# A change to a kernel

A Trainium2 kernel in raw Bass. Each change is traced through the code before it is run; then its result is given, and at the end why.

## The inputs

From the reference program:

~~~python
D_MODEL = 1024
BATCH = 1
SEQ = 512
DEPTH = 1
HEAD_DIM = 64
SCALE = HEAD_DIM ** -0.5
EPS = 1e-6
NEG = -1e30
DIL_PAIRS = ((128, 1), (512, 4), (2048, 16))
N_DIL_GROUPS = len(DIL_PAIRS)
HEADS_A = 8
WIDTH_A = N_DIL_GROUPS * HEADS_A * HEAD_DIM
OUT_A = HEADS_A * HEAD_DIM
ROT_DIM_A = HEAD_DIM // 4
THETA_PARTIAL = 500000.0
HEADS_B_Q = 8
HEADS_B_KV = 2
WIDTH_B_Q = HEADS_B_Q * HEAD_DIM
WIDTH_B_KV = HEADS_B_KV * HEAD_DIM
OUT_B = WIDTH_B_Q
Q_BLOCK = 128
GRID_W = 64
THETA_AXIAL = 10000.0
N_BRANCHES = 2
IN_COLS = 3 * WIDTH_A + WIDTH_B_Q + 2 * WIDTH_B_KV + N_BRANCHES * D_MODEL
N_EXPERTS = 32
TOP_K = 4
D_FF = 1024
SWIGLU_LIMIT = 7.0
SWIGLU_ALPHA = 1.702
EXPERT_BLOCK = 128
DEPTH_2 = 2
CHUNK = 64
NEG_INF = -1e30
N_BRANCH = 3
BR_WIDTH = 512
SGU_BLOCK = 128
SGU_GROUPS = 8
SGU_GROUP_DIM = BR_WIDTH // SGU_GROUPS
MLA_HEADS = 8
MLA_NOPE = 64
MLA_ROPE = 32
MLA_V = 64
MLA_QK = MLA_NOPE + MLA_ROPE
MLA_Q_RANK = 256
MLA_KV_RANK = 128
ROPE_BASE = 10000.0
def setup_inputs(seed=0):
    out = dict(first_inputs(seed))
    for name, value in second_inputs(seed + 1).items():
        if name != "x":
            out[name + "_2"] = value
    return out
def setup_inputs(seed=0):
    import zlib
    import numpy as np
    out = dict(_drawn_inputs(seed))
    spreads = {}
    factors = {'b_gate': 6.055,
     'kn_a': 4.745,
     'qn_b': 3.036,
     'b_gate_up': 3.193,
     'b_down': 3.562,
     'sgu_ln_b_2': 5.314,
     'mla_q_norm_g_2': 5.081,
     'mla_kv_norm_g_2': 3.425}
    for name, (base, spread) in spreads.items():
        noise = np.random.default_rng([zlib.crc32(name.encode()), seed]).standard_normal(out[name].shape)
        drawn = base * np.exp(spread * noise) if base else spread * noise
        out[name] = __import__('jax').numpy.asarray(drawn.astype(out[name].dtype))
    for name, factor in factors.items():
        out[name] = (out[name] * factor).astype(out[name].dtype)
    return out
~~~

## The kernel

This version passes the check below. Parts that the changes do not touch are left out, as marked.

~~~python
from contextlib import ExitStack
import numpy as np
import concourse.bass as bass
from concourse import mybir
P = 128
S = 512
TT = S // P
D = 1024
E = 64
EPS = 1e-6
NEG = -1e30
ATT_SCALE = E ** -0.5
DILATIONS = ((128, 1), (512, 4), (2048, 16))
GRID_W = 64
NE, TOPK = 32, 4
# ... lines 16 to 21 left out
MLA_SCALE = 96 ** -0.5
# ... lines 23 to 66 left out
        ("steps", np.tile(np.arange(LPE) * BS, (P, 1))),
# ... lines 68 to 70 left out
    def of(self, name):
        return self.get(name, 0)
    def step(self, by, times=1):
# ... lines 74 to 80 left out
def build(nc, A, out):
    ctx = ExitStack()
    with ctx:
        consts = constant_parts()
        AR = ctx.enter_context(nc.sbuf_tensor("arena", [P, 53200], F32))
        PS = ctx.enter_context(nc.psum_tensor("banks", [P, 8, 512], F32))
        H2D = nc.dram_tensor("h2_rows", [S, D], F32, kind="Internal").ap()
        YD = nc.dram_tensor("expert_rows", [S * TOPK, D], F32, kind="Internal").ap()
        X, HT, W, CON = 0, 4096, 8192, 12288
# ... lines 90 to 100 left out
        SC = off
        PTS = SC + 3072
        QST = PTS + 1536
        SM = QST + 1536
        GROW = SM + 1024
        BIG = GROW + 1536
        LB = BIG + 6144
        POST = MASKA
        def v(o, n, p=P, p0=0):
            return AR[p0:p0 + p, o:o + n]
        def v2(o, a, b, p=P, p0=0):
            return AR[p0:p0 + p, o:o + a * b].rearrange("p (a b) -> p a b", a=a)
# ... lines 113 to 118 left out
        hT = v2(HT, 8, S)
        Wh = [v2(W, 4, 512), v2(W + 2048, 4, 512)]
        names = ("ident_in x0_in x1_in x2_in x3_in x_nat x_done post_in gains_in const_in mask_in grow_in norm_sq norm_ms norm_sd norm_h tr tr_free "
                 "w0_in w1_in w0_free wb0_in wb1_in mm ev qk_sq qk_ms qk_sd qk_ready "
                 "biased qk sm p_rdy normed pt_rdy pt_free pv o_done "
                 "gb_in sig_in sig_out applied "
                 "h2_out logit_mm top_rdy top_exp sel_rdy pos_mm addr_rdy listed gathered gmat_rdy table_rdy "
                 "slot_in ch0 ch1 ch2 ch3 ch4 ch5 ch6 ch7 ch8 ch9 ch10 ch11 ch_free xt xt_free gu_rdy gu_out act_g sig_g act_rdy rows_out "
                 "y_rdy rsc_rdy tok_rdy scattered all_out bdown_in comb0 comb1 comb2 comb3 gt_rdy bias_added fin_mm x_out "
# ... lines 128 to 137 stand in the diff
            return count + BASE
        def apart(eng, count):
            if not isinstance(count, int):
                eng.sem_inc(SEM["seen"])
        V, AC, G, PE = nc.vector, nc.scalar, nc.gpsimd, nc.tensor
# ... lines 143 to 150 left out
        def sp_after(sp, c):
            for other in ("pe", "act", "dve", "pool"):
                sp.wait_ge(SEM[other + "_done"], c.of("fence"))
                apart(sp, c.of("fence"))
        class Stage:
            def __init__(self, counts, sp=None, pe=None, act=None, dve=None, pool=None, lead=None, fenced=True):
                self.counts = counts
                self.fenced = fenced
                self.lead = lead
                self.of_sp, self.of_pe, self.of_act, self.of_dve, self.of_pool = sp, pe, act, dve, pool
            def done(self, c):
                c.step(self.counts)
            def sp(self, sp, c):
                if self.fenced:
                    c["fence"] = c.of("fence") + 1
                if self.of_sp:
                    self.of_sp(sp, c)
                self.done(c)
            def pe(self, pe, c):
                if self.fenced:
                    fence("pe", pe, c)
                if self.of_pe:
                    self.of_pe(pe, c)
                self.done(c)
            def act(self, act, c):
                if self.fenced:
                    fence("act", act, c)
                if self.of_act:
                    self.of_act(act, c)
                self.done(c)
            def dve(self, dve, c):
                if self.fenced:
                    fence("dve", dve, c)
                if self.of_dve:
                    self.of_dve(dve, c)
                self.done(c)
            def pool(self, pool, c):
                if self.fenced:
                    fence("pool", pool, c)
                if self.of_pool:
                    self.of_pool(pool, c)
                self.done(c)
# ... lines 193 to 202 left out
        def tr_out(eng, who, c, k, dst, cnt, m=P):
            eng.wait_ge(SEM["tr"], up(c.of("tr") + k + 1))
            apart(eng, c.of("tr") + k + 1)
            src = PS[0:m, 4 + k % 4, 0:cnt * P].rearrange("p (a t) -> p a t", a=cnt)
# ... lines 207 to 212 left out
        def dense_sp(sp, c, k, src, plain=0, quartered=0, done=None):
            D_, F = c.of("D") + plain, c.of("F") + quartered
            M = c.of("M") + (plain if done is None else done)
            for h in range(2):
                dst, s_ = src(h)
                if h == 0:
                    sp.wait_ge(SEM["w0_free"], up(D_))
                    sp.wait_ge(SEM["mixed_w"], up(4 * F - 1))
                    sp.wait_ge(SEM["part_mm"], up(7 * F - 6))
                else:
                    sp.wait_ge(SEM["mm"], up(4 * M))
                    sp.wait_ge(SEM["mixed_w"], up(4 * F))
                    sp.wait_ge(SEM["part_mm"], up(7 * F - 2))
                sp.dma_start(dst, s_).then_inc(SEM["w0_in" if h == 0 else "w1_in"], 16)
        def dense_pe(pe, c, k, lhsT, kt, ncols, before=None, moving=None, early=None):
# ... lines 228 to 269 left out
            def part(self, i, w):
                return v2(self.parts[i], 2, w)
# ... lines 272 to 276 left out
            def mix(self, dve, c, f, n=512, some=(0, 1, 2, 3)):
                L, F, w = c.of("L") + f, c.of("F") + f, n // 2
                for i in some:
                    name, x, y, last_use = (("T1", "B12", "B11", 3), ("T2", "B22", "T1", 4),
                                            ("T3", "B22", "B12", 6), ("T4", "B21", "T2", 7))[i]
                    dve.wait_ge(SEM["w0_in" if i == 0 else "w1_in"], 16 * L + 16)
                    dve.wait_ge(SEM["part_mm"], up(7 * (F - 1) + last_use))
                    V.tensor_tensor(self.b(name, w), self.b(x, w), self.b(y, w), ALU.subtract).then_inc(SEM["mixed_w"], 1)
                    V.drain()
# ... lines 286 to 326 left out
            def act(self, act, c, k, f, i, n=512, across=False):
                T, F, w = c.of("T") + k, c.of("F") + f, 256 if across else n // 2
                bank, after, read = ((0, 1, 3), (2, 3, 1), (0, 4, 2), (0, 6, 0))[i]
                act.wait_ge(SEM["part_mm"], up(7 * F + after))
                act.wait_ge(SEM["ev"], up(4 * T - read))
                AC.activation(v(self.parts[i], 2 * w), PS[:, bank, 0:2 * w], ACT.Copy).then_inc(SEM["part_out"], 1)
            def dve(self, dve, c, k, f, i, dst, n=512, across=False):
                F, w = c.of("F") + f, 256 if across else n // 2
                row, col = ((0, 0), (0, 1), (1, 1), (1, 0))[i]
                if across:
                    row, col = col, row
                to = dst[:, 2 * row:2 * row + 2, w * col:w * col + w]
                def of(bank):
                    return PS[:, bank, 0:2 * w].rearrange("p (t x) -> p t x", t=2)
                bank, after, put = ((1, 2, 1), (2, 5, 3), (None, 6, 4), (3, 7, 4))[i]
                dve.wait_ge(SEM["part_mm"], up(7 * F + after))
                dve.wait_ge(SEM["part_out"], up(4 * F + put))
                one = self.part(1, w) if bank is None else of(bank)
                V.tensor_tensor(to, one, self.part((0, 2, 3, 3)[i], w), ALU.add).then_inc(SEM["ev"], 1)
        def unit(c, k, tt):
            return 4 * (c.of("T") + k) + tt + 1
# ... lines 348 to 362 left out
            def lead(self, sp, c):
                sp.dma_start(v(GROW, D), self.gain(c).partition_broadcast(P)).then_inc(SEM["grow_in"], 16)
# ... lines 365 to 416 left out
        def rotate(dst, src, tc, ts, nh, nb, half, paired=False):
# ... lines 418 to 544 left out
        QKC = {"tr": 4, "T": 1, "F": 1, "L": 1, "qk_sq": 4, "qk_ms": 4, "qk_sd": 4, "qk_ready": 4, "tile": 1}
        PARTS2 = [GAINS, MASKA + 1024, GROW + 1024, CO["ropeB_c"]]
        Q1 = Quarters([OA + 1024 * i for i in range(4)], VA, [VA + 4096 + 512 * i for i in range(4)], 0)
        def constants():
            def sp_(sp, c):
# ... lines 550 to 558 left out
        def project_first():
            first, inner = qk_tile(0, cfgA, None), qk_tile(0, cfgA, cfgA)
            qb, kb = qk_tile(6, cfgQB, cfgA, 256), qk_tile(7, cfgKB, cfgQB, 0)
            def qk_program(who):
                def run(eng, c):
# ... lines 564 to 575 left out
                    if who == "pe":
# ... lines 577 to 583 left out
                        for i in range(3):
                            dense_pe(eng, c.inside(8, {"F": 1}), 8 + i, lambda kk, tt: hT[:, kk, tt * P:(tt + 1) * P], 8, 512,
                                     None if i else turn_keys, early=None if i else turn_queries)
# ... lines 587 to 595 left out
                    if who == "dve":
                        eng.wait_ge(SEM["mask_in"], 16)
                return run
            def lead(sp, c):
                dense_sp(sp, c, 0, lambda h: rows(w_in, 8, h, 0, 512))
            def sp_(sp, c):
                sp.wait_ge(SEM["norm_h"], up(4))
                sp.dma_start(x3, A["x"][0].rearrange("(t p) d -> p t d", p=P)).then_inc(SEM["x_nat"], 16)
# ... lines 604 to 609 left out
            counts = {k: 8 * n for k, n in QKC.items()}
# ... lines 611 to 613 left out
        def attention(a):
            wide = a.get("wide")
            units = 4 * TT
            room = WIDE if wide else S
# ... lines 618 to 624 stand in the diff
                return a["turn"][u % 2]
            def score_bank(u, s):
                return 2 * s if wide else 2 * (u % 2) + s
            def stat(o, u, s, n=1):
                return v(SM + 128 + 8 * o + 2 * (u % 4) + s, n)
            def pe_(pe, c):
                def scores(u):
# ... lines 632 to 638 left out
                    last.then_inc(SEM["qk"], 1)
                def turn(u):
                    nt = tiles_of[u % TT]
                    pe.wait_ge(SEM["normed"], up(c.of("u") + u + 1))
                    for k in range(groups_of[u % TT]):
                        g = first_group[u] + k
                        pe.wait_ge(SEM["pt_free"], up(c.of("g") + g - 1))
                        for q in range(4 * k, min(2 * nt, 4 * k + 4)):
# ... lines 647 to 661 stand in the diff
                scores(1)
# ... lines 663 to 669 stand in the diff
            def act_(act, c):
                def exp(u):
                    act.wait_ge(SEM["sm"], up(c.of("u") + u + 1))
# ... lines 673 to 676 left out
                def copy(u):
                    nt = tiles_of[u % TT]
                    act.wait_ge(SEM["pv"], up(c.of("u") + u - 1))
                    for k in range(groups_of[u % TT]):
# ... lines 681 to 683 left out
                        AC.activation(v(turn_at(u) + 512 * k, n), PS[:, 4 + (c.of("g") + g) % 2, 0:n], ACT.Copy).then_inc(
# ... lines 685 to 687 left out
                for u in range(units):
                    copy(u)
                    if u + 2 < units:
                        exp(u + 2)
            def dve_(dve, c):
# ... lines 693 to 699 stand in the diff
                    for s in range(2):
                        b = score_bank(u, s)
                        sc = PS[:, b:b + 2].rearrange("p a b -> p (a b)")[:, 0:w]
                        V.tensor_tensor_reduce(out=v(prob(u, s), w), in0=sc, in1=a["mask"](p, s, i), scale=1.0,
                                               scalar=-3e38, op0=ALU.add, op1=ALU.max, accum_out=stat(2, u, s))
                    V.drain()
                    V.tensor_scalar(stat(0, u, 0, 2), stat(2, u, 0, 2), -a["scale"], None, ALU.mult).then_inc(SEM["sm"], 1)
                def norm(u):
# ... lines 708 to 712 left out
                        pr = v(prob(u, s), w)
                        last = V.tensor_scalar(pr, pr, stat(3, u, s), None, ALU.mult)
# ... lines 715 to 731 stand in the diff
            maskb = v(MASKA, MW // 2).bitcast(BF16)
            def in_token_order(o, src):
                return V.tensor_copy(v(o, S).rearrange("p (u r) -> p r u", r=4), src.rearrange("p (r u) -> p r u", r=4))
# ... lines 735 to 749 left out
            def value(p, s, i, q):
# ... lines 751 to 761 left out
        def transpose_stage(items):
            def units():
# ... lines 764 to 773 left out
            def pe_(pe, c):
                for k, tt, q, src, dst in units():
                    tr_pe(pe, c, k, [src[:, tt, (4 * q + a) * P:(4 * q + a + 1) * P] for a in range(4)])
            def dve_(dve, c):
                for k, tt, q, src, dst in units():
                    if k % 2 == 1:
                        dve.wait_ge(SEM["tr_free"], up(c.of("tr") + k))
                        apart(dve, c.of("tr") + k)
                        tr_out(dve, "dve", c, k, place(dst, q, tt), 4)
            def act2(act, c):
                for k, tt, q, src, dst in units():
                    if k % 2 == 0:
                        act.wait_ge(SEM["tr_free"], up(c.of("tr") + k))
# ... lines 787 to 812 stand in the diff
                return d4[:, :, tt * P:(tt + 1) * P]
# ... lines 814 to 821 stand in the diff
                        if h == 0:
                            pe.wait_ge(SEM["ev"], up(4 * T + tt - 3))
# ... lines 824 to 830 stand in the diff
            def pe_(pe, c0):
                def ahead(tt):
                    return lambda: turn(pe, c0, 0, tt)
                for n in range(0, 2):
# ... lines 835 to 863 stand in the diff
                    tr_out(act, "act", c0, 4 + tt, place(1, tt), 4)
            def dve_(dve, c0):
                if nbr == 2:
                    Q(c0).mix(dve, c0, 0, some=(0, 1))
                    Q(c0).sums_dve(dve)
                    Q(c0).mix(dve, c0, 0, some=(2, 3))
                else:
                    Q(c0).mix(dve, c0, 0)
                dve.wait_ge(SEM["gb_in"], 16 * c0.of("gb") + 16)
                for n in range(0, 2):
# ... lines 874 to 911 stand in the diff
            def sp_(sp, c0):
                dense_sp(sp, c0, 1, lambda h: rows(w_out(c0), 8, h, 512, 512), plain=1)
            def pe_(pe, c0):
                def copied(tt):
                    pe.wait_ge(SEM["tr_free"], up(c0.of("tr")))
                for n in range(0, 2):
                    if n == 0:
                        pe.wait_ge(SEM["tr_free"], up(c0.of("tr") - 4))
                    dense_pe(pe, c0.inside(n, {"T": 1, "L": 1}), 0, lambda kk, tt: mT[:, kk, tt * P:(tt + 1) * P], 8, 512,
                             None if n else copied, early=None if n else lambda tt: turn_last(pe, c0, tt))
            return lead, sp_, pe_
        def out_stage(mT, turn_last, w_out):
            lead, sp0, pe0 = out_products(mT, turn_last, w_out)
            def sp_(sp, c):
                sp0(sp, c)
                sp.wait_ge(SEM["mm"], up(made(c, 1, TT - 1)))
                for q in range(2, 12):
                    sp.dma_start(v(BIG + CH * q, CH), A["w_experts"][0, q]).then_inc(SEM[f"ch{q}"], 16)
                sp.wait_ge(SEM["norm_h"], up(c.of("norm_h") + 4))
                sp.dma_start(H2D.rearrange("(t p) d -> p t d", p=P), norm_ffn.hb(c)).then_inc(SEM["h2_out"], 16)
                sp.wait_ge(SEM["h2_out"], 16)
            def dve_(dve, c0):
# ... lines 934 to 938 left out
                        V.tensor_tensor(xs, xs, PS[:, tt], ALU.add).then_inc(SEM["ev"], 1)
# ... lines 940 to 942 left out
            def act_(act, c):
# ... lines 944 to 949 left out
            def pe_(pe, c):
                pe0(pe, c)
                def logits(tt):
                    pe.wait_ge(SEM["tr_free"], up(c.of("tr") + 2 * tt + 2))
                    for k in range(8):
                        last = PE.matmul(PS[:, tt, 0:NE], hT[:, k, tt * P:(tt + 1) * P],
                                         v2(WR, 8, NE)[:, k], start=(k == 0), stop=(k == 7))
                    last.then_inc(SEM["logit_mm"], 1)
# ... lines 958 to 988 left out
        def router_stage():
# ... lines 990 to 992 left out
            NOM = R + 1952
# ... lines 994 to 1005 left out
            def lead(sp, c):
                sp.dma_start(v2(WR, 8, NE), A["w_router"].rearrange("(k p) e -> p k e", p=P)).then_inc(SEM["slot_in"], 16)
                sp.dma_start(brow, A["b_router"].partition_broadcast(P)).then_inc(SEM["slot_in"], 16)
                sp.dma_start(v(BT, 512), A["b_gate_up_T"]).then_inc(SEM["slot_in"], 16)
                sp.dma_start(v(BD, D, NE), A["b_down"]).then_inc(SEM["bdown_in"], 16)
# ... lines 1011 to 1167 left out
        def part(q, k):
            return 4 * (q // 2) + 2 * (k // 4) + q % 2
# ... lines 1170 to 1435 left out
        YA, YB, YC = BIG, BIG + 2048, BIG + 4096
        def wl(name):
            return lambda c: A[name][bass.ds(c.of("layer"), 1)].rearrange("o a b -> (o a) b")
        w2 = wl("w_in_2")
        def q2(c):
            return Quarters([LB + 17258 + 1024 * i for i in range(4)], LB + 13162, PARTS2, 2 + c.of("layer"))
        def fast_hT(k0, cols, across=(), normed=False):
            def lead(sp, c):
                dense_sp(sp, c, k0, lambda h: rows(w2(c), 8, h, *cols[0]))
            def sp_(sp, c, some=None):
                for k in some or range(1, len(cols)):
                    dense_sp(sp, c, k0 + k, lambda h: rows(w2(c), 8, h, *cols[k]), quartered=k)
            def pe_(pe, c):
                for k, (c0, n) in enumerate(cols):
                    q2(c).pe(pe, c, k, k, n, k in across, norm_pre.turn_ahead(pe, norm_pre.back(c)) if normed and k == 0 else {})
            def act_(act, c, k, *parts):
                for i in parts:
                    q2(c).act(act, c, k, k, i, cols[k][1], k in across)
            def dve_(dve, c, k, dst, *parts):
                for i in parts:
                    q2(c).dve(dve, c, k, k, i, dst, cols[k][1], k in across)
                    if i == 3 and k + 1 < len(cols):
                        q2(c).mix(dve, c, k + 1, cols[k + 1][1])
            return lead, sp_, pe_, act_, dve_
# ... lines 1460 to 1552 left out
        QM, KV, DN, CQT, MQT, MKT = (LB + o for o in (0, 3072, 10240, 11904, 8192, 12288))
        CKVT, LROW = YC + 1536, CO["zeros"]
        def latent_stages():
# ... lines 1556 to 1618 left out
            def pe_(pe, c):
# ... lines 1620 to 1625 left out
            latents = Stage({"T": 2, "F": 2, "L": 2, "tr": 4}, sp=sp_, act=act_, dve=dve_, pe=pe_, lead=lead, fenced=False)
# ... lines 1627 to 1645 left out
            def act2(act, c):
                layer = c.of("layer")
                for n in range(4):
                    for tt in range(TT):
                        act.wait_ge(SEM["raised_mm"], up(raised_unit(layer, n, tt)))
                        if n < 2:
                            src = PS[:, tt, 0:384].rearrange("p (h e) -> p h e", h=4)
# ... lines 1653 to 1664 left out
            raised = Stage({}, pe=pe2, act=act2, dve=dve2, fenced=False)
            def heads():
# ... lines 1667 to 1675 left out
            def copy3(who, par):
                def run(eng, c):
                    for k, tt, hq, src, dst in heads():
                        if k % 2 == par:
                            eng.wait_ge(SEM["tr_free"], up(c.of("tr") + k))
# ... lines 1681 to 1683 left out
            turned = Stage({"tr": 16}, pe=pe3, act=copy3("act", 0), dve=copy3("dve", 1))
            def W_(i):
                return P * (i + 1)
# ... lines 1687 to 1726 stand in the diff
                return v(SC + 5120 + 256 * s, 256)
            def bias_at(p, s):
                return SC + 3072 + 1024 * (p % 2) + 512 * s
            def biases(pool, c0, pairs=(2, 3)):
                for p in pairs:
                    if p > 1:
                        pool.wait_ge(SEM["sm"], up(c0.of("u") + 4 * (p - 1)))
                    for s in range(2):
                        pool.wait_ge(SEM[f"bias_rows{s}"], 16 * (c0.of("biased") + p) + 16)
# ... lines 1736 to 1741 left out
                    G.drain().then_inc(SEM["biased"], 1)
            def rows_of(sp, c0, pairs=(2, 3)):
                for p in pairs:
                    if p:
                        sp.wait_ge(SEM["biased"], up(c0.of("biased") + p))
                    for s in range(2):
                        src = A["rel_rows"][c0.of("layer") * 8 + 2 * p + s]
                        sp.dma_start(raw(s), src).then_inc(SEM[f"bias_rows{s}"], 16)
# ... lines 1750 to 1756 stand in the diff
                "mask": lambda p, s, i: v(bias_at(p, s) + S - W_(i), W_(i))})
        def out_post_stage(mT, turn_last, w_out, YO):
            lead, products_sp, pe_ = out_products(mT, turn_last, w_out)
# ... lines 1760 to 1762 left out
            def sp_(sp, c):
                products_sp(sp, c)
            def act_(act, c):
                more = c.of("layer") == 0
                for n in range(2):
                    for tt in range(TT):
                        act.wait_ge(SEM["mm"], up(made(c, n, tt)))
                        AC.activation(v(YO + 4096 + 2048 * n + 512 * tt, 512), PS[:, tt], ACT.Square,
                                      accum_out=sq[:, 4 * n + tt:4 * n + tt + 1]).then_inc(SEM["post_sq"], 1)
                        if n:
                            act.wait_ge(SEM["post_ms"], up(c.of("post_ms") + tt + 1))
                            AC.activation(st[:, tt:tt + 1], st[:, tt:tt + 1], ACT.Sqrt).then_inc(SEM["post_sd"], 1)
# ... lines 1775 to 1781 left out
            def dve_(dve, c):
                more = c.of("layer") == 0
                dve.wait_ge(SEM["post_in"], 16 * c.of("layer") + 16)
                for n in range(2):
                    for tt in range(TT):
                        s_ = st[:, tt:tt + 1]
                        dve.wait_ge(SEM["post_sq"], up(c.of("post_sq") + 4 * n + tt + 1))
                        if n:
                            V.tensor_tensor(s_, sq[:, tt:tt + 1], sq[:, 4 + tt:5 + tt], ALU.add)
                            V.drain()
                            V.tensor_scalar(s_, s_, 1.0 / D, EPS, ALU.mult, ALU.add).then_inc(SEM["post_ms"], 1)
                        V.tensor_tensor(yo[:, tt, n * 512:(n + 1) * 512], PS[:, tt], v(POST + 512 * n, 512), ALU.mult).then_inc(SEM["ev"], 1)
                        if n:
# ... lines 1795 to 1797 left out
                            V.scalar_tensor_tensor(x3[:, tt], yo[:, tt], s_, x3[:, tt], ALU.mult, ALU.add).then_inc(SEM["x_done"], 1)
# ... lines 1799 to 1803 left out
        norm_mix = Norm(lambda c: A["norm_mix_g"], lambda c: BIG, lambda act, c, tt: act.wait_ge(SEM[f"x{tt}_in"], 16))
        norm_ffn = Norm(lambda c: A["norm_ffn_g"], lambda c: BIG, lambda act, c, tt: act.wait_ge(SEM["ev"], up(unit(c, 1, tt))))
        norm_pre = Norm(lambda c: A["pre_g_2"][bass.ds(c.of("grow") - 2, 1)].rearrange("o w -> (o w)"),
                        lambda c: BIG,
                        lambda act, c, tt: act.wait_ge(SEM["x_done"], up(4 * (c.of("grow") - 2) + tt + 1)))
# ... lines 1809 to 1815 stand in the diff
        out_1 = out_stage(mT, turn_last_1, lambda c: A["w_out"])
        route = router_stage()
        experts = expert_stage()
        combine = combine_stage()
        gating = sgu_stage()
        latents, raised, turn_latent, latent_attention = latent_stages()
# ... lines 1822 to 1830 stand in the diff
        for st in (gating, latents, raised, turn_latent, latent_attention, heads_2,
                   chunk_attention, turn_2, merge_2, out_2):
            for k, n in st.counts.items():
                per_layer[k] = per_layer.get(k, 0) + n
# ... lines 1835 to 1837 left out
        def _(sp):
# ... lines 1839 to 1855 left out
            for layer in range(0, 2):
                cl = c.inside(layer, per_layer)
                gating.sp(sp, cl)
                latents.lead(sp, cl)
                latents.sp(sp, cl)
                raised.sp(sp, cl)
                heads_2.lead(sp, cl)
# ... lines 1863 to 1869 stand in the diff
                out_2.lead(sp, cl)
                out_2.sp(sp, cl)
                if layer == 0:
                    gating.lead(sp, c.inside(1, per_layer))
# ... lines 1874 to 1876 left out
        def _(pe):
# ... lines 1878 to 1903 left out
        def _(act):
# ... lines 1905 to 1930 left out
        def _(dve):
# ... lines 1932 to 2014 left out
    A = {k: nc.dram_tensor(f"in_{k}", a.shape, mybir.dt.from_np(a.dtype), kind="ExternalInput").ap() for k, a in m.items()}
# ... lines 2016 to 2019 left out
~~~

## The check

Each version is built for the chip and then run in the instruction-level simulator with its race detector on. The run must end, and the outputs must be finite and agree with the reference within bounds. A version can fail by a data race, a semaphore race, a deadlock, NaN or inf, wrong values, a read of memory that it has not written, or a refusal by the build. The simulator fills memory that was never written with NaN and refuses most reads of bytes that still belong to an earlier tile.

## Change 1, to the kernel above

~~~diff
--- before.py
+++ after.py
@@ -128,10 +128,11 @@
                  "column_rdy gt_mm row_mm ws_in ws_rdy sgu_mm sgu_seen mla_in raised_mm raised_ev sgu_in ln_sd lat_ms lat_sd lat_rdy "
                  "bias_rows0 bias_rows1 seen post_sq post_ms post_sd "
                  "part_mm part_out mixed_w mixed_h v_sum lat_sq z_sig "
+                 "fill_w fill_mm z_out "
                  "pe_done act_done dve_done pool_done").split()
         SEM = {n: ctx.enter_context(nc.semaphore(n)) for n in names}
         BASE = 16
-        FROM_ZERO = set("ident_in mla_in x0_in x1_in x2_in x3_in x_nat post_in gains_in const_in mask_in grow_in w0_in w1_in wb0_in wb1_in h2_out gb_in gathered slot_in ch0 ch1 ch2 "
+        FROM_ZERO = set("fill_w ident_in mla_in x0_in x1_in x2_in x3_in x_nat post_in gains_in const_in mask_in grow_in w0_in w1_in wb0_in wb1_in h2_out gb_in gathered slot_in ch0 ch1 ch2 "
                         "ch3 ch4 ch5 ch6 ch7 ch8 ch9 ch10 ch11 scattered bdown_in comb0 comb1 comb2 comb3 x_out ws_in bias_rows0 "
                         "bias_rows1 seen pe_done act_done dve_done pool_done".split())
         def up(count):
@@ -618,7 +619,19 @@
             tiles_of = [a["W"](i) // P for i in range(TT)]
             groups_of = [-(-2 * nt // 4) for nt in tiles_of]
             first_group = [sum(groups_of[x % TT] for x in range(u)) for u in range(units + 1)]
-            KC = {"u": units, "g": first_group[units], "pairs": 4, "biased": 4 if a.get("sp") else 0}
+            fill = a.get("fill")
+            KC = {"u": units, "g": first_group[units], "pairs": 4, "biased": 4 if a.get("biased") else 0}
+            if fill:
+                KC["filled"] = len(fill["tiles"])
+                KC |= fill["counts"]
+            def steps_of(u):
+                for t, (first, last) in enumerate(fill["units"] if fill else ()):
+                    if first <= u <= last:
+                        n, at = last - first + 1, u - first
+                        return list(range(8 * t + at * 8 // n, 8 * t + (at + 1) * 8 // n))
+                return []
+            def value_bank(p):
+                return 6 if fill else 6 + p % 2
             def prob(u, s):
                 return SC + room * (2 * (u % 3) + s)
             def turn_at(u):
@@ -647,15 +660,26 @@
                             last = PE.transpose(PS[:, 4 + (c.of("g") + g) % 2, (q % 4) * P:(q % 4 + 1) * P],
                                                 v(prob(u, q // nt) + (q % nt) * P, P), ident)
                         last.then_inc(SEM["pt_rdy"], 1)
+                def filling(steps):
+                    for n in steps:
+                        t, kk = n // 8, n % 8
+                        if n == 0:
+                            fill["ready"](pe, c)
+                        if kk == 0:
+                            pe.wait_ge(SEM[fill["out_sem"]], up(fill["out_count"](c) + t))
+                        last = PE.matmul(PS[:, 7], fill["still"](fill["tiles"][t], kk), fill["moving"](fill["tiles"][t], kk),
+                                         start=(kk == 0), stop=(kk == 7))
+                        if kk == 7:
+                            last.then_inc(SEM["fill_mm"], 1)
                 def values(u):
                     p, i = u // TT, u % TT
                     nt = tiles_of[i]
                     if i == 0:
-                        pe.wait_ge(SEM["o_done"], up(c.of("pairs") + p - 1))
+                        pe.wait_ge(SEM["o_done"], up(c.of("pairs") + p - (0 if fill else 1)))
                     pe.wait_ge(SEM["pt_free"], up(c.of("g") + first_group[u + 1]))
                     for q in range(nt):
                         for s in range(2):
-                            last = PE.matmul(PS[E * s:E * (s + 1), 6 + p % 2, i * P:(i + 1) * P], a["value"](p, s, i, q),
+                            last = PE.matmul(PS[E * s:E * (s + 1), value_bank(p), i * P:(i + 1) * P], a["value"](p, s, i, q),
                                              v(turn_at(u) + (s * nt + q) * P, P), start=(q == 0), stop=(q == nt - 1))
                     last.then_inc(SEM["pv"], 1)
                 scores(0)
@@ -663,7 +687,10 @@
                 for u in range(units):
                     if u + 2 < units:
                         scores(u + 2)
+                    steps = steps_of(u)
+                    filling(steps[:len(steps) // 2])
                     turn(u)
+                    filling(steps[len(steps) // 2:])
                     if u:
                         values(u - 1)
                 values(units - 1)
@@ -693,7 +720,7 @@
                 def top(u):
                     p, i = u // TT, u % TT
                     w = a["W"](i)
-                    if i == 0 and a.get("sp"):
+                    if i == 0 and a.get("biased"):
                         dve.wait_ge(SEM["biased"], up(c.of("biased") + p + 1))
                     dve.wait_ge(SEM["pt_rdy"], up(c.of("g") + first_group[max(u - 2, 0)]))
                     dve.wait_ge(SEM["qk"], up(c.of("u") + u + 1))
@@ -715,17 +742,27 @@
                     last.then_inc(SEM["normed"], 1)
                 def finish(p):
                     dve.wait_ge(SEM["pv"], up(c.of("u") + TT * (p + 1)))
-                    a["finish"](p, PS[:, 6 + p % 2]).then_inc(SEM["o_done"], 1)
+                    a["finish"](p, PS[:, value_bank(p)]).then_inc(SEM["o_done"], 1)
+                def filled(u):
+                    for n in steps_of(u):
+                        if n % 8 == 7:
+                            if n == 7:
+                                fill["ready_out"](dve, c)
+                            dve.wait_ge(SEM["fill_mm"], up(c.of("filled") + n // 8 + 1))
+                            fill["out"](fill["tiles"][n // 8], PS[:, 7]).then_inc(SEM[fill["out_sem"]], 1)
                 top(0)
                 top(1)
                 norm(0)
                 for u in range(units):
+                    if u:
+                        filled(u - 1)
                     if u + 2 < units:
                         top(u + 2)
                     if u + 1 < units:
                         norm(u + 1)
-                    if u % TT == 1 and u > TT:
+                    if u % TT == (0 if fill else 1) and u >= TT:
                         finish(u // TT - 1)
+                filled(units - 1)
                 finish(3)
             return Stage(KC, pe=pe_, act=act_, dve=dve_, pool=a.get("pool"), sp=a.get("sp"))
         def attention_first():
@@ -787,26 +824,36 @@
                         apart(act, c.of("tr") + k)
                         tr_out(act, "act", c, k, place(dst, q, tt), 4)
             return Stage({"tr": total}, pe=pe_, act=act2, dve=dve_)
-        def merge_stage(base, WB, GS, nbr, yT, w_branch, w_gate, gate_bias, gb_at, Q):
+        def merge_stage(base, WB, GS, nbr, yT, w_branch, w_gate, gate_bias, gb_at, Q, early=None):
             merged = v2(base, TT, D)
-            KC = {"T": 2 * nbr, "M": nbr, "F": nbr, "L": nbr, "B": nbr, "sig": 4 * nbr}
-            wb = [v2(WB, 2, 512), v2(WB + 1024, 2, 512)]
+            over = 1 if early else 0
+            KC = {"T": 2 * nbr - over, "M": nbr, "F": nbr - over, "L": nbr - over, "B": nbr, "sig": 4 * nbr}
+            def wb(n, b, h):
+                return v2((GS if over and not n + b else WB) + 1024 * h, 2, 512)
+            def of_gates(n, b):
+                return b if n else b - over
+            def gate_at(n, b, tt):
+                return GS + 512 * tt if n or b >= over else early(tt)
             def gate_weights(c0, n, b):
                 return lambda h: rows(w_gate[0](c0), 8, h, n * 512 + w_gate[1] + b * D, 512)
             def lead(sp, c0):
-                dense_sp(sp, c0, 0, gate_weights(c0, 0, 0))
+                dense_sp(sp, c0, 0, gate_weights(c0, 0, over))
+            def branch_weights(sp, c0, n, b):
+                src = w_branch(c0, b).rearrange("(k p) n -> p k n", p=P)
+                for h in range(2):
+                    sp.dma_start(wb(n, b, h), src[:, 2 * h:2 * h + 2, n * 512:n * 512 + 512]).then_inc(SEM[f"wb{h}_in"], 16)
             def sp_(sp, c0):
                 sp_after(sp, c0)
                 sp.dma_start(v(gb_at, nbr * D), gate_bias(c0).partition_broadcast(P)).then_inc(SEM["gb_in"], 16)
                 for n in range(0, 2):
                     c = c0.inside(n, KC)
                     for b in range(nbr):
-                        if n + b:
-                            dense_sp(sp, c, b, gate_weights(c0, n, b), quartered=b, done=-n * nbr)
-                        sp.wait_ge(SEM["mm"], up(4 * (c.of("M") + b)))
-                        src = w_branch(c0, b).rearrange("(k p) n -> p k n", p=P)
-                        for h in range(2):
-                            sp.dma_start(wb[h], src[:, 2 * h:2 * h + 2, n * 512:n * 512 + 512]).then_inc(SEM[f"wb{h}_in"], 16)
+                        if n or b > over:
+                            dense_sp(sp, c, b, gate_weights(c0, n, b), quartered=of_gates(n, b), done=-n * nbr)
+                        if n or b >= over:
+                            if n or b > over:
+                                sp.wait_ge(SEM["mm"], up(4 * (c.of("M") + b)))
+                            branch_weights(sp, c0, n, b)
             merged_3, turned = merged, v2(base + 4096, 8, S)
             def place(n, tt):
                 d4 = turned[:, 4 * n:4 * n + 4]
@@ -814,8 +861,8 @@
             def turn(pe, c0, n, tt):
                 pe.wait_ge(SEM["applied"], up(c0.inside(n, KC).of("sig") + 4 * (nbr - 1) + tt + 1))
                 tr_pe(pe, c0, 4 * n + tt, [merged_3[:, tt, (4 * n + a) * P:(4 * n + a + 1) * P] for a in range(4)])
-            def branch(pe, c, b):
-                T, F, B = c.of("T") + 2 * b + 1, c.of("F") + b + 1, c.of("B") + b
+            def branch(pe, c, n, b):
+                T, F, B = c.of("T") + b + of_gates(n, b) + 1, c.of("F") + of_gates(n, b) + 1, c.of("B") + b
                 for h in range(2):
                     pe.wait_ge(SEM[f"wb{h}_in"], 16 * B + 16)
                     for tt in range(TT):
@@ -824,7 +871,7 @@
                             if tt == 0:
                                 pe.wait_ge(SEM["part_out"], up(4 * F))
                         for q in range(2):
-                            last = PE.matmul(PS[:, tt], yT[b][:, 2 * h + q, tt * P:(tt + 1) * P], wb[h][:, q],
+                            last = PE.matmul(PS[:, tt], yT[b][:, 2 * h + q, tt * P:(tt + 1) * P], wb(n, b, h)[:, q],
                                              start=(h + q == 0), stop=(h + q == 2))
                         if h == 1:
                             last.then_inc(SEM["mm"], 1)
@@ -835,29 +882,36 @@
                     c = c0.inside(n, KC)
                     for b in range(nbr):
                         hooks = {(2, 0): ahead(0), (2, 1): ahead(1), (4, 0): ahead(2), (4, 1): ahead(3)} if n and not b else {}
-                        Q(c).pe(pe, c, 2 * b, b, hooks=hooks)
-                        branch(pe, c, b)
+                        if n or b >= over:
+                            Q(c).pe(pe, c, b + of_gates(n, b), of_gates(n, b), hooks=hooks)
+                        branch(pe, c, n, b)
             def act_(act, c0):
                 for n in range(0, 2):
                     c = c0.inside(n, KC)
                     for b in range(nbr):
                         def sig(tt):
                             act.wait_ge(SEM["sig_in"], up(c.of("sig") + 4 * b + tt + 1))
-                            g = v(GS + 512 * tt, 512)
+                            g = v(gate_at(n, b, tt), 512)
                             AC.activation(g, g, ACT.Sigmoid).then_inc(SEM["sig_out"], 1)
+                        def part(i):
+                            Q(c).act(act, c, b + of_gates(n, b), of_gates(n, b), i)
+                        if not n and b < over:
+                            for tt in range(TT):
+                                sig(tt)
+                            continue
                         def back(tt):
                             if n and not b:
                                 tr_out(act, "act", c0, tt, place(0, tt), 4)
-                        Q(c).act(act, c, 2 * b, b, 0)
-                        Q(c).act(act, c, 2 * b, b, 1)
+                        part(0)
+                        part(1)
                         back(0)
                         back(1)
-                        Q(c).act(act, c, 2 * b, b, 2)
+                        part(2)
                         back(2)
                         back(3)
                         sig(0)
                         sig(1)
-                        Q(c).act(act, c, 2 * b, b, 3)
+                        part(3)
                         sig(2)
                         sig(3)
                 for tt in range(TT):
@@ -874,38 +928,39 @@
                     c = c0.inside(n, KC)
                     for b in range(nbr):
                         def result(i):
-                            Q(c).dve(dve, c, 2 * b, b, i, v2(GS, TT, 512))
+                            Q(c).dve(dve, c, b + of_gates(n, b), of_gates(n, b), i, v2(GS, TT, 512))
                         def logits(tt):
                             g = v(GS + 512 * tt, 512)
                             V.tensor_tensor(g, g, v(gb_at + b * D + n * 512, 512), ALU.add).then_inc(SEM["sig_in"], 1)
                         def apply(tt):
                             dve.wait_ge(SEM["sig_out"], up(c.of("sig") + 4 * b + tt + 1))
                             dve.wait_ge(SEM["mm"], up(made(c, b, tt)))
-                            g = v(GS + 512 * tt, 512)
+                            g = v(gate_at(n, b, tt), 512)
                             m = v(base + tt * D + n * 512, 512)
                             V.tensor_tensor(g if b else m, g, PS[:, tt], ALU.mult).then_inc(SEM["ev"], 1)
                             if b:
                                 V.drain()
                                 V.tensor_tensor(m, m, g, ALU.add)
                             V.drain().then_inc(SEM["applied"], 1)
-                        result(0)
-                        result(1)
-                        V.drain()
-                        logits(0)
-                        logits(1)
-                        result(2)
-                        result(3)
-                        V.drain()
-                        logits(2)
-                        logits(3)
-                        if n * nbr + b + 1 < 2 * nbr:
-                            Q(c).mix(dve, c, b + 1)
+                        if n or b >= over:
+                            result(0)
+                            result(1)
+                            V.drain()
+                            logits(0)
+                            logits(1)
+                            result(2)
+                            result(3)
+                            V.drain()
+                            logits(2)
+                            logits(3)
+                            if n * nbr + b + 1 < 2 * nbr:
+                                Q(c).mix(dve, c, of_gates(n, b) + 1)
                         for tt in range(TT):
                             apply(tt)
-            merge = Stage({"T": 4 * nbr, "M": 2 * nbr, "F": 2 * nbr, "L": 2 * nbr, "B": 2 * nbr, "sig": 8 * nbr, "gb": 1, "tr": 8}, sp=sp_, pe=pe_, act=act_, dve=dve_, lead=lead)
+            merge = Stage({"T": 4 * nbr - over, "M": 2 * nbr, "F": 2 * nbr - over, "L": 2 * nbr - over, "B": 2 * nbr, "sig": 8 * nbr, "gb": 1, "tr": 8}, sp=sp_, pe=pe_, act=act_, dve=dve_, lead=lead)
             def turn_last(pe, c, tt):
                 turn(pe, c.inside(1, {"sig": -8 * nbr, "tr": -8}), 1, tt)
-            return merge, turn_last, turned
+            return merge, turn_last, turned, branch_weights
         def out_products(mT, turn_last, w_out):
             def lead(sp, c0):
                 dense_sp(sp, c0, 0, lambda h: rows(w_out(c0), 8, h, 0, 512))
@@ -1687,40 +1742,58 @@
             def finish(p, ps):
                 o = v(YB + p * 512, S)
                 return V.tensor_tensor(o, ps, o, ALU.mult)
-            return latents, raised, turned, attention({"turn": (PTS, PTS + 1024), "scale": MLA_SCALE, "W": W_, "finish": finish,
+            def z_weights(kk):
+                return v(QM + 512 * kk, 512) if kk < 6 else v(QST + 512 * (kk - 5), 512)
+            def z_sp(sp, c):
+                sp_after(sp, c)
+                src = w2(c).rearrange("(k p) n -> p k n", p=P)[:, :, bass.ds(4000, 512)]
+                sp.dma_start(v2(QM, 6, 512), src[:, 0:6]).then_inc(SEM["fill_w"], 16)
+                sp.dma_start(v2(QST + 512, 2, 512), src[:, 6:8]).then_inc(SEM["fill_w"], 16)
+            z_fill = {"tiles": (0, 1, 2, 3), "units": ((2, 5), (6, 9), (10, 12), (13, 15)), "counts": {"fw": 2, "z_out": 4},
+                      "ready": lambda pe, c: pe.wait_ge(SEM["fill_w"], 16 * c.of("fw") + 32),
+                      "still": lambda t, kk: z_weights(kk)[:, t * P:(t + 1) * P], "moving": lambda t, kk: hT[:, kk],
+                      "out_sem": "z_out", "out_count": lambda c: c.of("z_out"), "ready_out": lambda dve, c: None,
+                      "out": lambda t, ps: V.tensor_copy(v(YC + 512 * t, 512), ps)}
+            return latents, raised, turned, attention({"fill": z_fill, "sp": z_sp, "turn": (PTS, PTS + 1024), "scale": MLA_SCALE, "W": W_, "finish": finish,
                 "scores": lambda p, s, i: [(v(MQT + s * 512 + p * 1024 + i * P, P, 96),
                                             v(MKT + s * 512 + p * 1024, W_(i), 96), 0, W_(i))],
                 "value": lambda p, s, i, q: v(KV + q * 1280 + p * 320 + s * 160 + 96, E),
                 "mask": lambda p, s, i: v(CO["chunk_mask"] + S - W_(i), W_(i))})
         CQK, CV = LB, LB + 4096
+        GATE_W, GATE_B = LB + 8192, LB + 12288
+        def early_gate(tt):
+            return LB + (6656, 7680, 6144, 7168)[tt]
         def chunk_stages():
             c0s = 1952 + 512
-            lead, sp0, pe_, act0, dve0 = fast_hT(0, [(c0s + 1536, 512), (c0s, 512), (c0s + 512, 512), (c0s + 1024, 512)],
-                                                        across=(0, 1, 2))
+            lead, sp0, pe_, act0, dve0 = fast_hT(0, [(c0s, 512), (c0s + 512, 512), (c0s + 1024, 512)], across=(0, 1))
             def sp_(sp, c):
                 sp_after(sp, c)
                 rows_of(sp, c, (0,))
                 sp0(sp, c, (1,))
                 rows_of(sp, c, (1,))
-                sp0(sp, c, (2, 3))
+                src = w2(c).rearrange("(k p) n -> p k n", p=P)[:, :, bass.ds(4512, 512)]
+                sp.dma_start(v2(GATE_W, 8, 512), src).then_inc(SEM["fill_w"], 16)
+                sp.dma_start(v(GATE_B, 512), A["gate_b_2"][bass.ds(c.of("layer"), 1)].rearrange("o w -> (o w)")[0:512].partition_broadcast(P)).then_inc(
+                    SEM["fill_w"], 16)
+                sp0(sp, c, (2,))
             def act_(act, c):
-                act0(act, c, 0, 0, 1, 2, 3)
-                for tt in (2, 3, 0, 1):
-                    act.wait_ge(SEM["ev"], up(unit(c, 0, 2 if tt > 1 else 3)))
-                    AC.activation(v(YC + 512 * tt, 512), v(SC + 512 * tt, 512), ACT.Sigmoid).then_inc(SEM["z_sig"], 1)
-                for k in range(1, 4):
+                act0(act, c, 0, 0, 1, 2)
+                for tt in range(TT):
+                    AC.activation(v(SC + 512 * tt, 512), v(YC + 512 * tt, 512), ACT.Sigmoid).then_inc(SEM["z_sig"], 1)
+                act0(act, c, 0, 3)
+                for k in range(1, 3):
                     act0(act, c, k, 0, 1, 2, 3)
             def dve_(dve, c):
                 q2(c).mix(dve, c, 0)
-                dve0(dve, c, 0, v2(SC, TT, 512), 0, 1, 2, 3)
-                for n, q in enumerate((2, 3, 0, 1)):
+                dve0(dve, c, 0, v2(CQK, TT, 512), 0, 1, 2, 3)
+                for n in range(TT):
                     dve.wait_ge(SEM["z_sig"], up(6 * c.of("layer") + 3 + n))
-                    V.tensor_tensor(v(YC + 512 * q, 512), v(YC + 512 * q, 512), v(SC + 512 * q, 512), ALU.mult)
-                for k in range(1, 4):
-                    dve0(dve, c, k, v2(CQK + 2048 * (k - 1), TT, 512), 0, 1, 2, 3)
+                    V.tensor_tensor(v(YC + 512 * n, 512), v(YC + 512 * n, 512), v(SC + 512 * n, 512), ALU.mult)
+                for k in range(1, 3):
+                    dve0(dve, c, k, v2(CQK + 2048 * k, TT, 512), 0, 1, 2, 3)
             def pool_(pool, c):
                 biases(pool, c, (0, 1))
-            heads = Stage({"T": 4, "F": 4, "L": 4}, sp=sp_, pe=pe_, act=act_, dve=dve_, lead=lead, pool=pool_)
+            heads = Stage({"T": 3, "F": 3, "L": 3}, sp=sp_, pe=pe_, act=act_, dve=dve_, lead=lead, pool=pool_)
             def W_(i):
                 return P * (i + 1)
             def raw(s):
@@ -1750,7 +1823,17 @@
             def finish(p, ps):
                 o = v(YC + p * 512, S)
                 return V.tensor_tensor(o, ps, o, ALU.mult)
-            return heads, attention({"turn": (LB + 6144, LB + 7168), "scale": ATT_SCALE, "W": W_, "finish": finish, "pool": biases, "sp": rows_of,
+            def chunk_sp(sp, c):
+                merge_2.lead(sp, c)
+                rows_of(sp, c)
+                sp.wait_ge(SEM["qk"], up(c.of("u") + 4 * TT))
+                branch_weights_2(sp, c, 0, 0)
+            gate_fill = {"tiles": (0, 1, 2, 3), "units": ((0, 3), (4, 7), (8, 11), (12, 15)), "counts": {"fw": 2},
+                         "ready": lambda pe, c: pe.wait_ge(SEM["fill_w"], 16 * c.of("fw") + 32),
+                         "still": lambda t, kk: hT[:, kk, t * P:(t + 1) * P], "moving": lambda t, kk: v(GATE_W + 512 * kk, 512),
+                         "out_sem": "sig_in", "out_count": lambda c: c.of("sig"), "ready_out": lambda dve, c: None,
+                         "out": lambda t, ps: V.tensor_tensor(v(early_gate(t), 512), ps, v(GATE_B, 512), ALU.add)}
+            return heads, attention({"fill": gate_fill, "biased": True, "turn": (LB + 13162, LB + 14186), "scale": ATT_SCALE, "W": W_, "finish": finish, "pool": biases, "sp": chunk_sp,
                 "scores": lambda p, s, i: [(v(CQK + p * 512 + i * P, P, E, E * s),
                                             v(CQK + 2048 + p * 512, W_(i), E, E * s), 0, W_(i))],
                 "value": lambda p, s, i, q: v(CV + q * 512 + p * P + s * E, E),
@@ -1809,7 +1892,7 @@
         mixed = first_norm()
         heads_1 = project_first()
         dilated, grouped = attention_first()
-        merge_1, turn_last_1, mT = merge_stage(
+        merge_1, turn_last_1, mT, _ = merge_stage(
             BIG + 4096, BIG + 12288, BIG + 14336, 2, [v2(OA, 4, S), v2(OB, 4, S)], lambda c, b: A["w_proj_a"] if b == 0 else A["w_proj_b"],
             (lambda c: w_in, 5376), lambda c: A["b_gate"], BIG + 16384,
             lambda c: Quarters([BIG + 18432, BIG + 19456, BIG + 20480, BIG + 25600], BIG, PARTS2, 1))
@@ -1822,9 +1905,9 @@
         heads_2, chunk_attention = chunk_stages()
         YT = [v2(LB, 4, S), v2(YB, 4, S), v2(YC, 4, S)]
         turn_2 = transpose_stage([(v2(YA, TT, 512), YT[0], 4)])
-        merge_2, turn_last_2, mT2 = merge_stage(
+        merge_2, turn_last_2, mT2, branch_weights_2 = merge_stage(
             LB + 4096, PTS, LB + 2048, 3, YT, lambda c, b: A["w_branch_2"][bass.ds(c.of("layer"), 1)].rearrange("o n c d -> (o n) c d")[b],
-            (w2, 4512), lambda c: A["gate_b_2"][bass.ds(c.of("layer"), 1)].rearrange("o w -> (o w)"), SC, q2)
+            (w2, 4512), lambda c: A["gate_b_2"][bass.ds(c.of("layer"), 1)].rearrange("o w -> (o w)"), SC, q2, early_gate)
         out_2 = out_post_stage(mT2, turn_last_2, wl("w_out_2"), LB)
         output = output_stage()
         per_layer = {"layer": 1}
@@ -1863,7 +1946,6 @@
                 turn_latent.sp(sp, cl)
                 latent_attention.sp(sp, cl)
                 heads_2.sp(sp, cl)
-                merge_2.lead(sp, cl)
                 chunk_attention.sp(sp, cl)
                 turn_2.sp(sp, cl)
                 merge_2.sp(sp, cl)
~~~

### Trace

**Step 1, hunks in order.**
1. Semaphores `fill_w` (from zero), `fill_mm`, `z_out`.
2. `attention`: `fill`, `steps_of`, `value_bank`; counter keys `filled`, `fw`, `z_out`; the `biased` flag.
3. PE: `filling` into bank 7; `values` into bank 6 with a stricter `o_done` wait.
4. PE loop calls `filling` around `turn`.
5. DVE `top` tests `biased`.
6. DVE `filled`; `finish` moves to u%4==0 when filling.
7. `merge_stage`: `early`, `over`, `wb(n,b,h)`, `branch_weights`; a changed `mm` wait.
8. `branch` gets n; new T and F indices.
9. PE, ACT and DVE loops skip the first gate.
10. Stage counts reduced by `over`; one more return value.
11. Latent attention gets `z_fill`, `z_sp`; `chunk_stages` drops z, loads `GATE_W` and `GATE_B`.
12. Chunk attention gets `gate_fill`, a new `turn` place, and `chunk_sp` with `merge_2.lead` and the first branch weights.
13. Call sites, and `merge_2.lead` removed from the sp loop.

**Step 2, z weights.** `z_weights` uses QM..QM+3072 and QST+512..QST+1536. KV starts at LB+3072. The turn slots are PTS..PTS+2048, which ends at QST+512, and SM starts at QST+1536. Nothing overlaps. `sp_after` precedes the loads, so the fenced earlier stages have left QM.

**Step 3, can `fill_w` be met early?** The z pair gives 32 and PE waits 16*0+32, so both must be complete. The gate pair is issued after the `sp_after` of `heads_2`, when PE has already passed its first wait. The chunk wait is 16*2+32 = 64. In each case one wait covers the whole pair, and `GATE_B` reaches DVE through PE's `fill_mm`. No early passage here.

**Step 4, PSUM.** Scores take banks 0 to 3, transposes 4 and 5, values 6, filling 7. Tile t starts only at `out_sem` of t earlier outputs, so bank 7 is evacuated first. Bank 6 is reused after `o_done` = p.

**Step 5, does the single value bank deadlock?** `values(4)` runs at PE u=5 and needs `o_done` 1. DVE reaches `finish(0)` at u=4, needing `pv` 4 from `values(3)` at PE u=4. Before that DVE does `top(6)` (`scores(6)`, also PE u=4, printed first) and `norm(5)` (on ACT, `exp(5)` follows `copy(3)`). PE's `turn(4)` needs `norm(4)` from DVE u=3. The order advances. At u=8 and u=12 the same pattern holds.

**Step 6, filling by hand.** z tile 0 is u=2..5: steps 0,1; 2,3; 4,5; 6,7. At PE u=6 step 8 waits `z_out` 1, given by `filled(5)` first at DVE u=6. Tile 2, units 10..12, takes 16,17; 18,19,20; 21,22,23. Tile 3 ends with 29,30,31 at u=15, and `filled(15)` precedes `finish(3)`. In the chunk stage step 8 at u=4 waits one `sig_in`, from `filled(3)`. No cycle appears.

**Step 7, z values.** Stationary is the weights, moving is `hT[:, kk]`, so each output is 128 features by 512 tokens, as `finish` reads at YC+512p. The column 4000 equals 1952+512+1536. In `heads_2`, ACT takes parts 0 to 2, then the sigmoids, then part 3; DVE's parts 2 and 3 wait `part_out` 4, which ACT reaches unaided. z is multiplied after `z_sig` 3+n.

**Step 8, early gates.** The targets are LB+6656, 7680, 6144 and 7168 for tt 0 to 3. CV ends at LB+6144, `GATE_W` is LB+8192..12288, `GATE_B` ends at LB+12800, and the new turn slots are LB+13162..15210. In `apply`, n=0, m is LB+4096+1024*tt: 4096, 5120, 6144, 7168. tt 2 and 3 are exactly in place, while 0 and 1 sit in n=1 places written later. `sig_in` gets 4 from attention and 20 from merge, matching 24.

**Step 9, merge indices.** For n=0, b=0 the branch has T=0, F=0. For b=1 the gate has T=1, F=0 and the branch T=2, F=1. n=0 adds T 5, F 2, L 2; n=1 adds T 6, F 3, L 3; totals 11, 5, 5 equal the stage counts. Loads: b=1 in `lead`, b=2, then three, which is five. `mix(of_gates+1)` follows the same sequence.

**Step 10, first branch weights in memory.** `wb(0,0,h)` lies at LB+2048..4096, the K part of CQK. `chunk_sp` waits `qk` of u+16, so all scores are complete. The gate results later written there wait on a `part_mm` that follows branch 0 on PE, whose matmuls complete in program order. The memory is safe.

**Step 11, can the first branch weights' wait be met by other increments?** `chunk_sp` issues b=0 with `.then_inc(SEM[f"wb{h}_in"], 16)` for h=0 and h=1. Nobody waits on these there. Next come `turn_2` and merge's `sp_after`, which waits only `pe_done`, `act_done`, `dve_done` and `pool_done`. PE bumps its fence on entering the merge stage, before `branch`, which holds the only printed waits on `wb{h}_in`.

Merge's `sp_` then does nothing for n=0, b=0. At b=1, `if n or b > over` is 1>1, false, so the `mm` wait is skipped and `branch_weights(sp, c0, 0, 1)` is issued at once. The destination differs (PTS), but the semaphores are the same. The former code held b=1 behind `mm` 4*(M+1), hence behind PE's consumption of b=0.

With B=0, PE waits `wb0_in` ≥ 16. In flight can be b=0's load and b=1's load, up to 32 increments. Per the Trainium skill's DMA page, up to 16 engines each post +1 as they finish, DMAs on one issuing queue do not complete in FIFO order, and two in-flight DMAs sharing a semaphore can pass the first wait on a mixture. So 16 may be, say, 12 from b=0 and 4 from b=1, and branch 0 could read unlanded weights in GS. The intervening fences give time but no order, since no engine observed b=0's completion. `wb1_in` has the same exposure.

**Step 12, remaining places.** For b=2 the wait `mm` 4*(M+2) follows branch 1, and PE has consumed both earlier loads, so only the first two overlap. In `merge_1` over=0, so b=1 waits 4*(M+1). `merge_2.lead` uses unchanged D, F and M, and its `w0_in` reuse is held by `mixed_w`, which follows DVE's wait. `rows_of` reuses `bias_rows{s}` only behind `biased`. These are ordered.

**Step 13, weighing.** Addresses, banks, counts and queue progress close. The open fault is the pair of unordered loads on `wb0_in` and `wb1_in` for b=0 and b=1. It exists in both layers by program structure, and a detector that follows ordering should report the wait as reachable by different increments even if the data landed in time. A data race on GS is its consequence, ranked after it. The forecast is a semaphore race at branch 0's weight wait.

Verdict before the run: it fails with a semaphore race (chance of passing: 22 in 100).

### Result

The version failed with a semaphore race.

~~~text
SemaphoreRace: SP (I-505) increments semaphore 121:wb0_in from 80 to 96 and is not ordered after PE (I-5174)'s wait for it >= 80, which can be met by SP (I-498) (incremented it to 80) and also by this update: on hardware the wait may pass after either.
~~~

## Trying a fix

Step 11 found this. With `B` = 4 in layer 0, PE's wait is for 80; SP I-498 is load b=0 and I-505 load b=1, raising `wb0_in` to 96. SP must see b=0 land on both semaphores, `wb1_in` included, before it issues b=1.

~~~diff
--- before.py
+++ after.py
@@ -854,4 +854,7 @@
                             if n or b > over:
                                 sp.wait_ge(SEM["mm"], up(4 * (c.of("M") + b)))
+                            elif over:
+                                for h in range(2):
+                                    sp.wait_ge(SEM[f"wb{h}_in"], 16 * c.of("B") + 16)
                             branch_weights(sp, c0, n, b)
             merged_3, turned = merged, v2(base + 4096, 8, S)
~~~

Both b=1 increments now come after the b=0 increments that PE's waits count, in both layers. SP issued b=0 earlier and that load depends only on completed scores, so the new waits cannot close a cycle. No address, bank or counter changes, and `merge_1` has `over` 0. The remaining risk is a second ordering or value fault that the first stop hid, likely in lines left out. Chance of passing: 80 in 100.

The patched version passed the check.

The pass confirms that waiting on SP for b=0's `wb0_in` and `wb1_in` increments cures the fault in the simulator; the patched version was not run on a chip. "SP must see b=0 land" is too strong: holding b=1 for branch 0's `mm` would also order it. The early b=0 load stays, and b=1 still need not wait for branch 0; only the overlap of the two loads is given up.

## Why change 1 failed

The message reports that load b=1's increment is not ordered after PE's wait. For a wait for at least a count, an increment that the wait did not count is safe if it is ordered after the wait, or after the increments that the wait counted. Before the change, the `mm` wait gave the first order, because branch 0's final matmuls follow PE's weight waits. The patch gives the second.

By the Trainium skill's page "DMA: Bandwidth & Descriptors", two DMAs in flight on one semaphore can fill a count together before the first has fully landed. A chip running the failing version could therefore start branch 0 on weights in `GS` that have not all landed, although the first load is issued earlier (not run).

The trace in hindsight. The forecast of a semaphore race was right, and step 11 decided it.

Step 11 is false in its absolute counts: "With B=0, PE waits `wb0_in` ≥ 16". `merge_1` has already made four loads, so B = 4 in layer 0 and the wait is 80, as the message prints. The mixture of 16 increments holds only as counted above 64. Step 12 is too broad in saying that `rows_of` reuses `bias_rows{s}` "only behind `biased`": `if p:` skips that wait for pair 0, which in layer 1 is issued after the `sp_after` of `heads_2` instead.

The secondary data race on `GS` named in step 13 was not reported for the patched version, where b=0's increments have all arrived before SP issues b=1. The fence part of step 11 rests on left-out lines.

To carry over. When a load is moved earlier into another stage, check the next load on the same semaphore: unless one wait covers both loads, the next one must still be issued only after the consumer has passed its wait for the first, or after the first load's full increment has been seen, even if the two destinations differ.
